# A change to a kernel

A Trainium2 kernel in Tile. Each change is traced through the code before it is run; then its result is given, and at the end why.

## The inputs

From the reference program:

~~~python
D_MODEL = 1024
BATCH = 1
SEQ = 1024
DEPTH = 2
CTX_LEN = 256
GRID_W = 64
N_MIXERS = 2
N_ATTN_LAYERS = (DEPTH + 1) // 2
N_SSD_LAYERS = DEPTH // 2
EPS = 1e-6
ATTN_HEAD_DIM = 64
ATTN_HEADS = D_MODEL // ATTN_HEAD_DIM
ATTN_KV_HEADS = 4
ATTN_GROUP = ATTN_HEADS // ATTN_KV_HEADS
ATTN_WIDTH = ATTN_HEADS * ATTN_HEAD_DIM
ATTN_KV_WIDTH = ATTN_KV_HEADS * ATTN_HEAD_DIM
ATTN_IN = 2 * ATTN_WIDTH + 2 * ATTN_KV_WIDTH
WINDOW = 128
BLOCK = 128
ROPE_BASE = 10000.0
SSD_WIDTH = 2 * D_MODEL
SSD_HEAD_DIM = 64
SSD_HEADS = SSD_WIDTH // SSD_HEAD_DIM
SSD_GROUPS = 8
SSD_HEADS_PER_GROUP = SSD_HEADS // SSD_GROUPS
SSD_STATE = 128
SSD_CONV = 5
SSD_CHUNK = 128
SSD_CONV_DIM = SSD_WIDTH + 2 * SSD_GROUPS * SSD_STATE
SSD_IN = SSD_WIDTH + SSD_CONV_DIM + 2 * SSD_HEADS
kernel_name = "hybrid_swa_ssd_diffusion_prefix"
_drawn_inputs = setup_inputs
def setup_inputs(seed: int = 0) -> dict:
    key = jax.random.key(seed)
    ks = jax.random.split(key, 20)
    f32 = jnp.float32
    nrm = lambda k, shape, s: jax.random.normal(k, shape, f32) * s
    dt0 = jnp.exp(jax.random.uniform(ks[12], (N_SSD_LAYERS, 2, SSD_HEADS), f32,
                                     math.log(1e-3), math.log(1e-1)))
    return {
        'x': nrm(ks[0], (BATCH, SEQ, D_MODEL), 1.0),
        'c': nrm(ks[1], (BATCH, D_MODEL), 1.0),
        'ctx': nrm(ks[2], (BATCH, CTX_LEN, D_MODEL), 1.0),
        'c_ctx': nrm(ks[3], (D_MODEL,), 1.0),
        'w_ada': nrm(ks[4], (DEPTH, D_MODEL, 3 * D_MODEL), 0.5 * D_MODEL ** -0.5),
        'b_ada': nrm(ks[5], (DEPTH, 3 * D_MODEL), 0.02),
        'attn_w_in': nrm(ks[6], (N_ATTN_LAYERS, D_MODEL, ATTN_IN), D_MODEL ** -0.5),
        'attn_sink': nrm(ks[7], (N_ATTN_LAYERS, ATTN_HEADS), 0.5),
        'attn_w_out': nrm(ks[8], (N_ATTN_LAYERS, ATTN_WIDTH, D_MODEL), ATTN_WIDTH ** -0.5),
        'ssd_w_in': nrm(ks[9], (N_SSD_LAYERS, D_MODEL, SSD_IN), D_MODEL ** -0.5),
        'ssd_conv_w': nrm(ks[10], (N_SSD_LAYERS, SSD_CONV, SSD_CONV_DIM), SSD_CONV ** -0.5),
        'ssd_conv_b': nrm(ks[11], (N_SSD_LAYERS, SSD_CONV_DIM), 0.02),
        'ssd_dt_bias': dt0 + jnp.log(-jnp.expm1(-dt0)),
        'ssd_a_log': jnp.log(jax.random.uniform(ks[13], (N_SSD_LAYERS, 2, SSD_HEADS), f32, 1.0, 16.0)),
        'ssd_d': 1.0 + nrm(ks[14], (N_SSD_LAYERS, SSD_HEADS), 0.1),
        'ssd_norm_w': 1.0 + nrm(ks[15], (N_SSD_LAYERS, SSD_WIDTH), 0.1),
        'ssd_w_out': nrm(ks[16], (N_SSD_LAYERS, SSD_WIDTH, D_MODEL), SSD_WIDTH ** -0.5),
        'final_norm_w': 1.0 + nrm(ks[17], (D_MODEL,), 0.1),
    }
def setup_inputs(seed=0):
    import zlib
    import numpy as np
    out = dict(_drawn_inputs(seed))
    spreads = {}
    factors = {'ctx': 3.868, 'attn_sink': 8.0, 'ssd_conv_b': 6.717, 'ssd_d': 4.949}
    for name, (base, spread) in spreads.items():
        noise = np.random.default_rng([zlib.crc32(name.encode()), seed]).standard_normal(out[name].shape)
        drawn = base * np.exp(spread * noise) if base else spread * noise
        out[name] = __import__('jax').numpy.asarray(drawn.astype(out[name].dtype))
    for name, factor in factors.items():
        out[name] = (out[name] * factor).astype(out[name].dtype)
    return out
~~~

## The kernel

This version passes the check below. Parts that the changes do not touch are left out, as marked.

~~~python
from collections import deque
from contextlib import ExitStack
import concourse.bass as bass
import concourse.tile as tile
from concourse import mybir
from concourse._compat import with_exitstack
from concourse.masks import make_identity
F32 = mybir.dt.float32
BF16 = mybir.dt.bfloat16
F32R = mybir.dt.float32r
AF = mybir.ActivationFunctionType
ALU = mybir.AluOpType
PSUM = bass.MemoryType.PSUM
DRAM = bass.MemoryType.DRAM
P = 128
D = 1024
KT = D // P
LAT = 1024
CTX = 256
EPS = 1e-6
# ... lines 21 to 28 left out
R = 4
# ... lines 30 to 34 left out
BUFS = dict(
    wr=2, wh=2, wl=2, arow=1, rr512=2, sqt=3, ut=3, ar=3, ah=2, al=2,
    pj=1, S=2, pt=2, pv=1,
    rope_b=2, qf=3, qh=3, ql=2, kHH=2, kLL=2, qs=2, sgt=2, sm=7, mx=2, nm=2, es=2, sums=2, ph=2, pl=2, co=1, ot=2,
    oraw=3, h1=2, h1k=8, wada=8, sqa=1,
    cacc=2, cctx=1, bT=2, cT=2, xn4=4, xn2=1, bn4=4, bn2=1, sz=2, xw=2, hf=2, hx=2, fd=2, bd=2, y2=1, xs=1, uT=2, pj2=2, psX=3, sk=2, dg=2,
)
VLAST = 0
G0 = 6
# ... lines 44 to 50 stand in the diff
OUT = 4 * 30 * 3 * N512
POST = 0.5
DTLATE = 40.0
LATE = 12.0
CLATE = 9.2, 10.6
PACE_S = 1.85
SEGS = (2.6, 2.4, 2.2, 2.25)
_STOP = None
class Queue:
    def __init__(self):
        self.q, self.late, self.now, self.lag = deque(), deque(), 0.0, 0.0
    def extend(self, steps):
        self.q.extend(steps)
    append = lambda self, step: self.q.append(step)
    def pop(self):
        if not self.q:
            self.late.popleft()[1]()
            return
        f = self.q.popleft()
        if isinstance(f, tuple):
            self.late = deque(sorted([*self.late, *((self.now + f[0], x) for x in f[1])], key=lambda v: v[0]))
        else:
            f()
    def run(self, cost):
        self.now += cost
        self.lag += cost
        while self.lag >= POST and self.q:
            self.pop()
            self.lag -= POST
        while self.late and self.late[0][0] <= self.now:
            self.late.popleft()[1]()
    def drain(self, n):
        while n and (self.q or self.late):
            self.pop()
# ... lines 85 to 87 left out
class Kernel:
    def __init__(self, ctx, tc, a, dump=None):
        self.ctx, self.tc, self.nc, self.a = ctx, tc, tc.nc, a
        self.dump = dump or {}
        self.n = 0
    def pool(self, name, bufs=1, space=None, ctx=None, side=None):
        kw = {} if side is None else {"side": side}
        if space is not None:
            kw["space"] = space
        if space != DRAM:
            kw["reuse_waits"] = "tile"
        return (ctx or self.ctx).enter_context(self.tc.tile_pool(name=name, bufs=bufs, **kw))
    def t(self, pool, shape, dt, tag, bufs=None):
        self.n += 1
        kw = {"bufs": bufs or BUFS.get(tag, 1)}
        return pool.tile(shape, dt, tag=tag, name=f"{tag}_{self.n}", **kw)
    def build(self):
# ... lines 105 to 110 left out
        self.ident = t(cp, [P, P], F32, "ident")
        make_identity(nc, self.ident)
        self.ones = t(cp, [P, P], F32, "ones")
        nc.vector.memset(self.ones, 1.0)
        self.eps = t(cp, [P, 1], F32, "eps")
        nc.vector.memset(self.eps, EPS)
        self.mhalf = t(cp, [P, 4], F32, "mhalf")
        nc.vector.memset(self.mhalf, -0.5)
        self.ptag = "aps"
        self.mod = [t(cp, [P, 24, 2], F32, f"mod{i}") for i in range(2)]
        self.h_d = [[t(self.dr, [P, n], F32, f"h{k}_{i}") for i, (_, n) in enumerate(TT)] for k in range(KT)]
        with ExitStack() as c1:
            self.load_cond(self.pool("cond", ctx=c1))
# ... lines 124 to 128 left out
        with ExitStack() as c1:
            self.psA = self.pool("psB", space=PSUM, ctx=c1)
            self.ptag = "pj2"
            self.layer1(c1)
    def load_cond(self, p):
# ... lines 134 to 140 left out
        nc.vector.scalar_tensor_tensor(cs, in0=th, scalar=1.0, in1=cc, op0=ALU.add, op1=ALU.mult)
        self.sel = t(cp, [P, 2], F32, "sel")
        nc.vector.tensor_reduce(self.sel, self.ident.rearrange("p (j r) -> p r j", r=32)[:, 0:2], axis=mybir.AxisListType.X, op=ALU.add)
# ... lines 144 to 146 left out
    def adaln_cols(self, blocks, pool, ps):
        nc, t = self.nc, self.t
        st = {}
# ... lines 150 to 157 left out
                    nc.tensor.matmul(st["ps"][32 * j : 32 * j + 32], self.cs[:, k, :], st[j], start=k == 0, stop=k == KT - 1)
        def fin():
            row = t(self.pq, [P, 512], F32, "qf")
            nc.scalar.copy(row, st["ps"])
            mt = t(ps, [P, 512], F32, "aps", 2)
            for j in range(4):
                nc.tensor.transpose(mt[:, j * P : (j + 1) * P], row[:, j * P : (j + 1) * P], self.ident)
            mv = mt.rearrange("p (j q c) -> p j q c", j=4, q=4)
            for q, (layer, n) in enumerate(blocks):
                m = self.mod[layer][:, n * 4 : n * 4 + 4, :]
                nc.vector.tensor_tensor(m, mv[:, :, q, :2], self.bada[:, layer, n * 4 : n * 4 + 4].unsqueeze(2).broadcast_to([P, 4, 2]), op=ALU.add)
                if n // 2 == 2 and layer == 0:
                    nc.vector.tensor_scalar_mul(m, m, 0.5)
        return [lambda k=k, q=q: step(k, q) for k in range(KT) for q in range(4)] + [fin]
    def split_w(self, raw, shape, eng=None, pool=None):
# ... lines 173 to 175 left out
        nc.scalar.copy(h, raw)
        l = self.t(pool, shape, F32R, "wl")
        (eng or nc.vector).tensor_tensor(l, raw, h, op=ALU.subtract)
# ... lines 179 to 183 left out
    def mm3(self, ps, pairs, first=True, last=True):
        n = len(pairs)
        for i, (lh, ll, rh, rl) in enumerate(pairs):
            self.nc.tensor.matmul(ps, lh, rh, start=first and i == 0, stop=False)
            self.nc.tensor.matmul(ps, lh, rl, start=False, stop=False)
            self.nc.tensor.matmul(ps, ll, rh, start=False, stop=last and i == n - 1)
# ... lines 190 to 193 left out
    def proj_h(self, pspool, ws, rH, rL, i, tag="pj", m=P):
        out = []
        for _ in self.proj_g(out, pspool, ws, rH, rL, i, tag, m):
            pass
        return out[0]
    def proj_g(self, out, pspool, ws, rH, rL, i, tag="pj", m=P, parts=1):
        n = TT[i][1]
        e = KT // len(ws)
        ps = self.t(pspool, [P, 1024 if tag == "S" else 512], F32, tag)
        out.append(ps)
        for q in range(parts):
            ks = range(q * KT // parts, (q + 1) * KT // parts)
            self.mm3(ps[:m, :n], [(ws[k // e][0][:, k % e, :m], ws[k // e][1][:, k % e, :m], rH[i][:, k, :], rL[i][:, k, :]) for k in ks], q == 0, q == parts - 1)
            if q < parts - 1:
                yield
    def rstd(self, pool, pspool, sq, n, width):
        nc = self.nc
        ps = self.t(pspool, [P, 512], F32, "pj")
        nc.tensor.matmul(ps[:, :n], self.ones, sq, start=True, stop=True)
        r = self.t(pool, [P, n], F32, "sqa")
        nc.scalar.activation(r, ps[:, :n], AF.Sqrt, bias=self.eps, scale=1.0 / width)
        nc.vector.reciprocal(r, r)
        return r
    def sumsq(self, pool, parts, n):
        nc = self.nc
        acc = self.t(pool, [P, n], F32, "sqa")
        for k, h in enumerate(parts):
            if k == 0:
                nc.scalar.activation(acc, h, AF.Square)
            else:
                s = self.t(pool, [P, n], F32, "sqt")
                nc.scalar.activation(s, h, AF.Square)
                nc.vector.tensor_add(acc, acc, s)
        return acc
    def alloc_u(self, i):
        self.uH[i] = self.t(self.up, [P, KT, TT[i][1]], F32R, f"uH{i}")
        self.uL[i] = self.t(self.up, [P, KT, TT[i][1]], F32R, f"uL{i}")
    def modulate(self, layer, h, r, i, k, pool=False):
        nc = self.nc
        c = 0 if i < 2 else 1
        m = self.mod[layer]
        sc, sh = m[:, 8 + k, c : c + 1], m[:, k, c : c + 1]
        uh, ul = self.uH[i][:, k, :], self.uL[i][:, k, :]
        if pool:
            nc.gpsimd.tensor_tensor(h, h, r, op=ALU.mult)
            nc.vector.tensor_scalar(out=h, in0=h, scalar1=sc, scalar2=sh, op0=ALU.mult, op1=ALU.add)
            nc.scalar.copy(uh, h)
            nc.vector.tensor_sub(ul, h, uh)
        else:
            nc.vector.scalar_tensor_tensor(h, in0=h, scalar=sc, in1=r, op0=ALU.mult, op1=ALU.mult)
            self.cast = nc.scalar.activation(uh, h, AF.Identity, bias=sh)
            return nc.vector.scalar_tensor_tensor(ul, in0=h, scalar=sh, in1=uh, op0=ALU.add, op1=ALU.subtract)
# ... lines 246 to 248 left out
    def layer0(self):
# ... lines 250 to 252 left out
        self.psA = self.pool("psA", space=PSUM, ctx=cps)
# ... lines 254 to 256 left out
        wvp = self.pool("wv", ctx=cw)
# ... lines 258 to 260 left out
        self.wp = self.pool("wq", ctx=cw)
        p = self.pq = self.pool("qp", ctx=cw)
        c0 = ExitStack()
        self.q_d = [[t(self.dr, [4, 2, HD, n], F32, f"q{j}_{i}") for i, (_, n) in enumerate(TT)] for j in range(KV)]
        self.sg_d = [[t(self.dr, [2, P, n], F32, f"sg{j}_{i}") for i, (_, n) in enumerate(TT)] for j in range(KV)]
        wk = self.norm0(c0, p)
        c0.close()
        ckv = ExitStack()
        kvp = self.pool("kv", ctx=ckv, side="right")
# ... lines 270 to 281 left out
        with ExitStack() as c1:
            BUFS.update(S=2, pj=1)
            self.psA = self.pool("psT", space=PSUM, ctx=c1)
            self.attention(c1, ckv)
            BUFS.update(pj=2)
    def rstd_c(self, pool, acc, n, width, size=512, rout=None, dout=None):
        nc, t, ps = self.nc, self.t, self.psA
        pn = t(ps, [P, 512], F32, self.ptag)
        for b in range(n // P):
            nc.tensor.matmul(pn[:, b : b + 1], acc[:, b * P : (b + 1) * P], self.ones[:, 0:1], start=True, stop=True)
        return self.rstd_n(pool, pn, n, width, size, rout, dout)
    def rstd_n(self, pool, pn, n, width, size=512, rout=None, dout=None):
        nc, t, ps = self.nc, self.t, self.psA
        nb = n // P
        rc = t(pool, [P, 4], F32, "rc", 2)[:, :nb]
        nc.scalar.activation(rc, pn[:, :nb], AF.Sqrt, bias=self.eps, scale=1.0 / width)
        nc.vector.reciprocal(rc, rc)
        dg = t(*(dout or (pool, [P, 512], F32, "sqt"))).rearrange("p (b n) -> p b n", b=4)[:, :nb]
        nc.vector.tensor_tensor(dg, self.ident.unsqueeze(1).broadcast_to([P, nb, P]), rc.unsqueeze(2).broadcast_to([P, nb, P]), op=ALU.mult)
        pr = t(ps, [P, 512], F32, self.ptag)
        nc.tensor.matmul(pr[:, :n], self.ones, dg.rearrange("p b n -> p (b n)"), start=True, stop=True)
        r = t(*(rout or (pool, [P, size], F32, f"rr{size}")))[:, :n]
        nc.scalar.copy(r, pr[:, :n])
        return r
    def norm0(self, c0, p):
        nc, t, a = self.nc, self.t, self.a
        ps, u, m = self.psA, self.up, self.mod[0]
        p1 = self.pool("n0", ctx=c0, side="right")
# ... lines 310 to 314 left out
        def fetch(dst, src):
            with self.tc.issue_after(queue[-1].ins) if queue else ExitStack():
                queue.append(nc.sync.dma_start(dst, src))
# ... lines 318 to 331 left out
        def load_tok(i, b):
            tok[i, b] = t(p1, [P, D], F32, "tok", 2)
# ... lines 334 to 338 left out
        st = {}
        def strips(k):
# ... lines 341 to 345 left out
            nc.scalar.copy(row, st[k][:, : 2 * P])
            st[k] = st[k], row
        def sums(k):
            x, row = st.pop(k)
            for j in range(2):
                nc.tensor.matmul(x[:, 256 + 2 * j : 258 + 2 * j], row[:, j * P : (j + 1) * P], self.sel, start=True, stop=True)
            nc.vector.tensor_tensor(mv[:, :, k], x[:, 256:260].rearrange("p (s c) -> p s c", s=2), bv[:, :, k].unsqueeze(2).broadcast_to([P, 2, 2]), op=ALU.add)
        def spread(i, rc, n):
            nb = n // P
            nc.gpsimd.tensor_tensor(rc[:, :nb], rc[:, :nb], self.mhalf[:, :nb], op=ALU.pow)
            dg = t(p1, [P, 512], F32, "sqt", 2).rearrange("p (b n) -> p b n", b=4)[:, :nb]
            nc.vector.tensor_tensor(dg, self.ident.unsqueeze(1).broadcast_to([P, nb, P]), rc[:, :nb].unsqueeze(2).broadcast_to([P, nb, P]), op=ALU.mult)
            pr = t(ps, [P, 512], F32, "aps")
            nc.tensor.matmul(pr[:, :n], self.ones, dg.rearrange("p b n -> p (b n)"), start=True, stop=True)
            rr[i] = t(p1, [P, n], F32, f"rr{i}")
            nc.scalar.copy(rr[i], pr[:, :n])
# ... lines 362 to 364 left out
        def mean(ss, n):
            nc.vector.tensor_scalar_add(ss[:, : n // P], ss[:, : n // P], EPS)
        for k in range(3):
            load(k)
        acc = t(p1, [P, 512], F32, "sqa", 1)
        nc.scalar.activation(acc, hs[0][0], AF.Square)
        for k in range(1, KT):
            sq = t(p1, [P, 512], F32, "sqt", 2)
            nc.scalar.activation(sq, hs[0][k], AF.Square)
            nc.vector.tensor_tensor(acc, acc, sq, op=ALU.add)
        pn = t(ps, [P, 512], F32, "aps")
        for b in range(4):
            nc.tensor.matmul(pn[:, b : b + 1], acc[:, b * P : (b + 1) * P], self.ones[:, 0:1], start=True, stop=True)
        rc = t(p1, [P, 4], F32, "ss", 3)
        nc.vector.tensor_scalar(out=rc, in0=pn[:, :4], scalar1=1.0 / D, scalar2=EPS, op0=ALU.mult, op1=ALU.add)
        spread(0, rc, 512)
        split(0)
        strips(0)
        sums(0)
        strips(1)
        sums(1)
        self.alloc_u(0)
        pj = [t(ps, [P, 512], F32, "pj") for _ in range(G0)]
        def gates(k, xs):
# ... lines 389 to 395 left out
            return self.tc.issue_after(mm.ins)
        x1 = [None] * 2
        wk = [[], []]
        ss1, ss2 = [t(p1, [P, 4], F32, "ss", 3) for _ in range(2)]
        for k in range(KT):
            op = self.modulate(0, hs[0][k], rr[0], 0, k)
# ... lines 402 to 410 left out
            if 3 <= k < 7:
                with self.tc.issue_after(self.cast.ins):
# ... lines 413 to 417 left out
            if k == 6:
                mean(ss1, 512)
                spread(1, ss1, 512)
            with gates(k, range(3, G0)):
                if k + 2 < KT:
                    sums(k + 2)
            if k == 5:
                with self.tc.issue_after(queue[-1].ins):
                    queue.append(self.load_rope(p, 0, LAT))
# ... lines 427 to 429 left out
        self.alloc_u(1)
        with self.tc.issue_after(op.ins):
            for k in range(4):
                self.modulate(0, hs[1][k], rr[1], 1, k)
# ... lines 434 to 439 left out
        for k in range(4, KT):
            with self.tc.issue_after(outs[k - 2].ins):
                self.modulate(0, hs[1][k], rr[1], 1, k)
        with self.tc.issue_after(outs[-1].ins):
# ... lines 444 to 446 left out
            spread(2, ss2, CTX)
            self.alloc_u(2)
            for k in range(KT):
                self.modulate(0, hs[2][k], rr[2], 2, k)
        return wk
    def rope(self, pool, ps, i, out):
        nc = self.nc
        s, n = TT[i]
        b = self.t(pool, [P, 512], F32, "rope_b")
        s -= self.rope_o
        nc.vector.tensor_mul(out, ps, self.cos[:, s : s + n])
        nc.vector.stream_shuffle(b, ps, mask=[(j + 16) % 32 for j in range(32)])
        nc.gpsimd.tensor_tensor(b, b, self.sin[:, s : s + n], op=ALU.mult)
        nc.vector.tensor_add(out, out, b)
    def load_rope(self, p, s, n):
        self.rope_o = s
        self.cos = self.t(p, [P, n], F32, "cos")
# ... lines 464 to 470 stand in the diff
        l = t(p, [P, n], F32R, "ql")
        h = t(p, [P, n], F32R, "qh")
# ... lines 473 to 486 stand in the diff
            nc.sync.dma_start(self.q_d[x // 2][i][2 * (x % 2) + e, 1 - z], l[e * HD : (e + 1) * HD, :].bitcast(F32))
    def g_out(self, p, pj, x, i):
        nc, t = self.nc, self.t
        n = TT[i][1]
        th = t(p, [P, 512], F32, "qf")[:, :n]
        nc.scalar.activation(th, pj[:, :n], AF.Tanh, scale=0.5)
        op = nc.vector.scalar_tensor_tensor(th, in0=th, scalar=1.0, in1=pj[:, :n], op0=ALU.add, op1=ALU.mult)
        nc.sync.dma_start(self.sg_d[x // 2][i][x % 2], th)
        return op
    def q_step(self, p, w, x, i):
        self.q_out(p, self.proj_h(self.psA, w, self.uH, self.uL, i), x, i)
    def g_step(self, p, w, x, i):
        self.g_out(p, self.proj_h(self.psA, w, self.uH, self.uL, i), x, i)
    def qkvg(self, p, wk, wvp):
        nc, t, a = self.nc, self.t, self.a
        ps = self.psA
        nc.gpsimd.dma_start(self.mask, a["mask"])
        nc.sync.dma_start(self.sink, a["sink"].broadcast_to([P, HEADS]))
# ... lines 505 to 507 left out
        kh_d = [[t(self.dr, [P, n], F32, f"k{x}_{i}") for i, (_, n) in enumerate(TT)] for x in range(2)]
        wv = [self.load_w(a["wv"][q // 2, :, q % 2 * 512 : q % 2 * 512 + 512], 2, 256, pool=wvp, eng=nc.gpsimd) for q in range(4)]
        def kproj(x, i):
            s, n = TT[i]
            h, l = self.qk(p, self.proj_h(ps, wk[x], self.uH, self.uL, i), i)
# ... lines 513 to 517 left out
        def vproj(b):
# ... lines 519 to 524 left out
            nc.scalar.copy(v[:, b, :, :HD], pv)
# ... lines 526 to 528 left out
                kproj(x, i)
            if not VLAST:
                for b in range(s // P, (s + n) // P):
                    vproj(b)
        for b in range(NB if VLAST else 0):
            vproj(b)
        ada = []
        for blocks in ([(0, 4), (0, 5), (1, 0), (1, 1)], [(1, n) for n in range(2, 6)]):
            ada += self.adaln_cols(blocks, wvp, ps)
        def fill(m):
# ... lines 539 to 545 stand in the diff
                self.q_step(p, w, x, i)
                fill(n[x % 2 * 2 + (i == 0)])
        for x in range(8):
            w = self.load_halves(a["wg"][x])
            for i in (2, 0) if x >= G0 else (2,):
                self.g_step(p, w, x, i)
                fill(n[x % 2 * 2 + (i == 0)])
        fill(len(ada))
    def att_front(self, p, x, i, j, b):
        nc, t = self.nc, self.t
        ps = self.psA
# ... lines 557 to 573 left out
        sums = t(p, [P, R], F32, "sums")
        sms = []
        for r in range(R):
# ... lines 577 to 583 left out
            nc.vector.tensor_tensor_reduce(out=sm[:, :W], in0=Sv, in1=self.mask[:, m0 : m0 + W], scale=-SCALE, scalar=self.nsink[:, 4 * j + r : 4 * j + r + 1],
                                           op0=ALU.add, op1=ALU.min, accum_out=nm[:, r : r + 1])
            nc.scalar.activation(sm[:, :W], sm[:, :W], AF.Exp, bias=nm[:, r : r + 1], scale=-1.0, accum_out=sums[:, r : r + 1])
            sms.append(sm)
        es = t(p, [P, R], F32, "es")
        nc.gpsimd.tensor_tensor(es, nm, self.sink[:, 4 * j : 4 * j + 4], op=ALU.add)
        nc.scalar.activation(es, es, AF.Exp)
        nc.gpsimd.tensor_tensor(sums, sums, es, op=ALU.add)
        rs = t(p, [P, 2, 2, HD], F32, "rs", 2)
        nc.vector.reciprocal(sums, sums)
        nc.gpsimd.tensor_copy(rs, sums.rearrange("p (x e) -> p e x", e=2).unsqueeze(3).broadcast_to([P, 2, 2, HD]))
        return j, b, i, o, kb, sms, sg, rs
    def att_back(self, p, st, oH, oL, tick):
        nc, t = self.nc, self.t
        ps = self.psA
        j, b, i, o, kb, sms, sg, rs = st
        pv = t(ps, [P, 512], F32, "pv")
        for x, bb in enumerate(kb):
            pt = t(ps, [P, R, P], F32, "pt")
            for r in range(R):
                nc.tensor.transpose(pt[:, r, :], sms[r][:, x * P : (x + 1) * P], self.ident)
            ph = t(p, [P, R * P], F32R, "ph")
            pl = t(p, [P, R * P], F32R, "pl")
            ptf = pt.rearrange("p r n -> p (r n)")
            nc.scalar.copy(ph, ptf)
            nc.vector.tensor_sub(pl, ptf, ph)
            nc.tensor.matmul(pv, self.v[:, bb, j, :], ph, start=x == 0, stop=False)
            mm = nc.tensor.matmul(pv, self.v[:, bb, j, :], pl, start=False, stop=x == len(kb) - 1)
            self.last.append(mm.ins)
            tick()
        pt = t(ps, [P, 512], F32, "pt")
        for e in range(2):
            nc.tensor.transpose(pt[:, e * P : (e + 1) * P], rs[:, e].rearrange("p x d -> p (x d)"), self.ident)
        nc.vector.tensor_mul(sg, sg, pt[:, : 2 * P].rearrange("p (a n) -> p a n", a=2))
        co = t(p, [HD, 512], F32, "co")
        nc.scalar.copy(co, pv[HD:, :])
        ot = t(p, [P, 2, P], F32, "ot")
        for e in range(2):
            nc.vector.tensor_add(ot[e * HD : (e + 1) * HD].rearrange("p a n -> p (a n)"), pv[:HD, e * 256 : (e + 1) * 256], co[:, e * 256 : (e + 1) * 256])
        nc.gpsimd.tensor_tensor(ot, ot, sg, op=ALU.mult)
        oh = oH[i][:, 2 * j : 2 * j + 2, o : o + P]
        nc.scalar.copy(oh, ot)
        nc.gpsimd.tensor_tensor(oL[i][:, 2 * j : 2 * j + 2, o : o + P], ot, oh, op=ALU.subtract)
# ... lines 627 to 635 stand in the diff
        self.load_rope(pq, 512, 512)
        oH, oL = [None] * 3, [None] * 3
        self.qz = [t(p, [P, R, P], F32R, f"qz{z}") for z in range(2)]
        for z in range(2):
            nc.vector.memset(self.qz[z][(1 - z) * HD : (2 - z) * HD].bitcast(F32), 0.0)
        def qg1(src, out, x):
            w = self.load_halves(a[src][x], nc.gpsimd)
# ... lines 643 to 649 stand in the diff
            st = {}
            def late_half(m):
                raw = t(self.pa, [P, 4, P], F32, "ph")
                nc.sync.dma_start(raw, a["wo"][m][:, 512:].rearrange("p (k c) -> p k c", k=4))
                h, l = [t(self.pa, [P, 640], F32R, "sm")[:, :512].rearrange("p (k c) -> p k c", k=4) for _ in range(2)]
                nc.scalar.copy(h, raw)
                nc.gpsimd.tensor_tensor(l, raw, h, op=ALU.subtract)
                return h, l
            def one(m):
                if i == 1:
                    w = [self.load_w(a["wo"][m][:, :512], 4, eng=nc.gpsimd), late_half(m)]
                else:
                    w = self.load_halves(a["wo"][m], nc.gpsimd)
                yield
                p = self.po
                h1 = t(self.o1, [P, n], F32, "h1k") if i == 1 else t(p, [P, n], F32, "h1")
                if i == 1:
                    st[m] = h1
                nc.sync.dma_start(h1, self.xin(i)[m * P : (m + 1) * P, :])
                out = []
                yield from self.proj_g(out, ps, w, oH, oL, i, "S" if i == 1 and m % 3 else "pj", parts=1 if i == 1 else PARTS)
                pj = out[0]
                nc.vector.scalar_tensor_tensor(h1, in0=pj[:, :n], scalar=self.mod[0][:, 16 + m, c : c + 1], in1=h1, op0=ALU.mult, op1=ALU.add)
                nc.sync.dma_start(self.h_d[m][i], h1)
                if m == 0:
                    st["acc"] = t(p, [P, n], F32, "sqa")
                    nc.scalar.activation(st["acc"], h1, AF.Square)
                else:
                    sq = t(p, [P, n], F32, "ut")
                    nc.scalar.activation(sq, h1, AF.Square)
                    if i == 1 and m == KT - 1:
                        st["sq"] = sq
                    else:
                        nc.gpsimd.tensor_tensor(st["acc"], st["acc"], sq, op=ALU.add)
            def rstd_last(p):
                dtp = self.dt_tile0()
                self.chain = next(x for x in reversed(nc.cur_bb.bb.instructions) if x.engine == mybir.EngineType.PE)
                pn = t(ps, [P, 512], F32, "pt")
                def some(k):
                    for _ in range(k):
                        with self.tc.issue_after(self.chain):
                            next(dtp)
                some(6)
                for b in range(4):
                    for x, y in enumerate((st["acc"], st["sq"])):
                        with self.tc.issue_after(self.chain):
                            self.chain = nc.tensor.matmul(pn[:, b : b + 1], y[:, b * P : (b + 1) * P], self.ones[:, 0:1], start=x == 0, stop=x == 1).ins
                some(10)
                rc = t(p, [P, 4], F32, "rc")
                nc.vector.tensor_scalar(out=rc, in0=pn[:, :4], scalar1=1.0 / D, scalar2=EPS, op0=ALU.mult, op1=ALU.add)
                nc.gpsimd.tensor_tensor(rc, rc, self.mhalf, op=ALU.pow)
                dg = t(p, [P, n], F32, "ut").rearrange("p (b n) -> p b n", b=4)
                nc.vector.tensor_tensor(dg, self.ident.unsqueeze(1).broadcast_to([P, 4, P]), rc.unsqueeze(2).broadcast_to([P, 4, P]), op=ALU.mult)
                pr = t(ps, [P, 512], F32, "pt")
                with self.tc.issue_after(self.chain):
                    self.chain = nc.tensor.matmul(pr, self.ones, dg.rearrange("p b n -> p (b n)"), start=True, stop=True).ins
                some(8)
                next(dtp, None)
# ... lines 708 to 735 stand in the diff
            while done[i] < (total[i] if flush else min(total[i], -(-total[i] * seen[i] // count[i]))):
                with self.tc.high_priority(offset=-300), self.tc.issue_after(self.last[max(-len(self.last), -PACE)]):
                    if cur is None:
                        cur = nxt or fill[i].pop(0)()
                        if nxt is None:
                            next(cur)
                        nxt = None
                        src = next((fill[y] for y in (2, 0, 1)[(2, 0, 1).index(i) :] if fill[y]), None)
                        if src:
                            nxt = src.pop(0)()
# ... lines 746 to 751 stand in the diff
            if oH[i] is None:
                if i == 1:
                    i = 0
                    tick(True)
                    i = 1
                    cq.close()
                    self.po = self.pool("op", ctx=c0)
                n = TT[i][1]
                oH[i] = t(self.up, [P, KT, n], F32R, f"uH{i}")
                oL[i] = t(self.up, [P, KT, n], F32R, f"uL{i}")
            if x + AHEAD < len(units):
# ... lines 763 to 768 stand in the diff
        self.cdt = ExitStack()
        self.pdt = self.pool("dtp", ctx=self.cdt, side="right")
        with ExitStack() as c1:
            self.o1 = self.pool("o1", ctx=c1, side="right")
            self.dt_setup()
            steps = [f() for f in out_steps(1)]
            ahead = 2
            for x in steps[:ahead]:
                next(x)
            for n, x in enumerate(steps[:-1]):
                if n + ahead < len(steps) - 1:
# ... lines 780 to 786 stand in the diff
        if "u1" in self.dump:
            for i, (s, n) in enumerate(TT):
                self.dump_split("u1", self.uH[i], self.uL[i], i, n, s)
    def layer1(self, c0):
        with ExitStack() as c1:
            self.ssd(c1)
    def ssd_consts(self, p):
        nc, t, a = self.nc, self.t, self.a
        ps = self.psA
        NT = NCH + NCC
# ... lines 797 to 805 left out
        nc.sync.dma_start(self.dsk, a["ssd_d"].broadcast_to([P, 32]))
# ... lines 807 to 814 left out
        self.before = t(p, [P, P], mybir.dt.int32, "before")
        nc.vector.memset(self.before, 1)
        nc.gpsimd.affine_select(out=self.before, in_=self.before, pattern=[[-1, P]], compare_op=ALU.is_gt, fill=0, base=0, channel_multiplier=1)
    def dt_setup(self):
# ... lines 819 to 822 left out
        wr = t(q, [P, KT, 64], F32, "wdtr")
        nc.sync.dma_start(wr, a["w_dt"].rearrange("p (k c) -> p k c", k=KT))
        h, l = [t(q, [P, KT, 64], F32R, x) for x in ("wdth", "wdtl")]
        nc.scalar.copy(h, wr)
# ... lines 827 to 838 left out
        nc.scalar.copy(w["h"], raw)
        nc.vector.tensor_sub(w["l"], raw, w["h"])
    def dt_part(self, pj, tokens, n, lo):
        for k in range(KT):
            for y, (w, u) in enumerate(((0, self.uH), (0, self.uL), (1, self.uH))):
                self.nc.tensor.matmul(pj[:64, :n], self.wdt[w][:, k, :], tokens(u, k), start=k + y == 0, stop=k == KT - 1 and y == 2)
                yield n * N512 / 512
# ... lines 846 to 848 left out
    def dt_context(self):
        pj = self.t(self.psA, [P, 512], F32, "pt")
        for _ in self.dt_part(pj, lambda u, k: u[2][:, k, :], CTX, 512):
            pass
        for d in range(2):
            for f in range(2):
                self.dt_quad(pj[:, f * P : f * P + P], d, f, P, 512)
    def dt_tile0(self):
        pj = self.t(self.psA, [P, 512], F32, "pj")
        for k in range(KT):
            for y, (w, u) in enumerate(((0, self.uH), (0, self.uL), (1, self.uH))):
                self.chain = self.nc.tensor.matmul(pj[:64], self.wdt[w][:, k, :], u[0][:, k, :], start=k + y == 0, stop=k == KT - 1 and y == 2).ins
                yield
        for d in range(2):
            self.dt_quad(pj, d, 0, 512, 0)
    def dt_latent(self):
        for f in range(1, 2):
            pj = self.t(self.psA, [P, 512], F32, "psX")
            yield from self.dt_part(pj, lambda u, k: u[f][:, k, :], 512, 0)
            for d in range(2):
                self.dt_quad(pj, d, f, 512, 0)
    def dt_chain(self):
# ... lines 871 to 874 left out
        nc.vector.scalar_tensor_tensor(w1, in0=dt, scalar=-1.0, in1=dt, op0=ALU.mult, op1=ALU.min)
# ... lines 876 to 882 left out
        nc.vector.scalar_tensor_tensor(w1, in0=w4, scalar=1.0, in1=w1, op0=ALU.add, op1=ALU.mult)
        nc.vector.scalar_tensor_tensor(w1, in0=w1, scalar=0.5, in1=w3, op0=ALU.mult, op1=ALU.add)
# ... lines 885 to 889 left out
        nc.vector.scalar_tensor_tensor(dt, in0=dt, scalar=0.0, in1=w1, op0=ALU.max, op1=ALU.add)
# ... lines 891 to 893 left out
        nc.vector.tensor_scalar(out=da, in0=dt, scalar1=self.al, scalar2=None, op0=ALU.mult)
        nc.vector.tensor_tensor_scan(out=acs[:64], data0=keep[:64], data1=da[:64], initial=0.0, op0=ALU.mult, op1=ALU.add)
        nc.vector.tensor_tensor_scan(out=acs[64:, ::-1], data0=keep[64:, ::-1], data1=da[64:, ::-1], initial=0.0, op0=ALU.mult, op1=ALU.add)
# ... lines 897 to 905 left out
        nc.vector.tensor_sub(dd.rearrange("p (c n) -> p c n", n=P), tot.unsqueeze(2).broadcast_to([P, 5, P]), av)
# ... lines 907 to 915 left out
        def spread():
            ps = self.psA
            for b in range(5):
                sl = slice(b * P, (b + 1) * P)
                pt = t(ps, [P, 4, 2, 2, 32], F32, "psX")
                for x, y in enumerate((dd, acs, dt, ln)[: 1 if b == 4 else 4]):
                    nc.tensor.transpose(pt[:, x].rearrange("p d f h -> p (d f h)"), y[:, sl], self.ident)
                if b == 4:
                    nc.scalar.copy(self.dtdec[:, 8:10, :].rearrange("p f (d h) -> p d f h", d=2), pt[:, 0])
                else:
                    c = slice(b, b + 5, 4)
                    nc.scalar.copy(self.dtdec[:, c, :].rearrange("p f (d h) -> p d f h", d=2), pt[:, 0])
                    nc.scalar.copy(self.eacs[:, c, :].rearrange("p f (d h) -> p d f h", d=2), pt[:, 1])
                    nc.scalar.copy(self.dtb[:, c, :], pt[:, 2, 1])
                    nc.scalar.copy(self.vf[:, c, :], pt[:, 3, 0])
                    nc.vector.tensor_sub(self.vo[:, c, :], pt[:, 3, 1], self.vf[:, c, :])
            nc.sync.dma_start(self.eal, self.eal_d.broadcast_to([P, 64, NCH + NCC]))
        return spread
    def taps(self, x, raw, acc, lo, hi, n):
        nc = self.nc
        steps = [lambda: nc.scalar.activation(acc[:, lo:hi], raw[:, lo:hi], AF.Identity, scale=self.cw[:, x, 2:3], bias=self.cb[:, x : x + 1])]
        def tap(j):
            a, b = max(lo, 2 - j), min(hi, n + 2 - j)
            nc.vector.scalar_tensor_tensor(acc[:, a:b], in0=raw[:, a + j - 2 : b + j - 2], scalar=self.cw[:, x, j : j + 1], in1=acc[:, a:b], op0=ALU.mult, op1=ALU.add)
        return steps + [lambda j=j: tap(j) for j in (0, 1, 3, 4)]
    def silu(self, raw, acc):
        nc = self.nc
        return [lambda: nc.scalar.activation(raw, acc, AF.Tanh),
                lambda: nc.vector.scalar_tensor_tensor(acc, in0=raw, scalar=1.0, in1=acc, op0=ALU.add, op1=ALU.mult)]
    def pin(self, first):
        traced = self.nc.cur_bb.bb.instructions
        start = next(k for k in reversed(range(len(traced))) if traced[k] is first) + 1
        last = None
        for i in traced[start:]:
            if i.engine == mybir.EngineType.PE:
                if last is not None:
                    self.tc.add_manual_dep(i, last.name, mybir.DependencyInfo(mybir.DependencyClass.NoSync, mybir.DependencyReason.DATA), reason="pin")
                last = i
    def front(self, g, st, post, first=None):
        nc, t, a = self.nc, self.t, self.a
        ps, p, pf = self.psA, self.ps_, self.pf
        uH, uL = self.uH, self.uL
        def weights(src, kt, cols):
# ... lines 959 to 961 left out
            def high():
                w["h"] = t(self.wp, [P, kt, cols], F32R, "wh")
                nc.scalar.copy(w["h"], raw)
            def low():
                w["l"] = t(self.wp, [P, kt, cols], F32R, "wl")
                nc.vector.tensor_sub(w["l"], raw, w["h"])
            w["steps"] = [high, low]
            return w
        def need(w):
            while "l" not in w:
                post.pop()
# ... lines 973 to 976 left out
        def natural(raw, acc, dst, o, n, late=LATE):
            steps = []
            def tr(lo, hi):
# ... lines 980 to 982 left out
                for x in range(lo, hi):
                    nc.tensor.transpose(raw[:, x * P : (x + 1) * P], acc[:, x * P : (x + 1) * P], self.ident)
            def ev(d, lo, hi):
                nc.scalar.copy(d[:, :, o : o + P], raw[:, lo * P : hi * P].rearrange("p (c n) -> p c n", n=P))
            for d, lo, hi in dst:
                steps.append(lambda lo=lo, hi=hi: tr(lo, hi))
                steps.append(lambda d=d, lo=lo, hi=hi: ev(d, lo, hi))
            return [(late, steps[::2] + steps[1::2])]
        tiles = [(16 + g, "bT"), (2 * g, 0), (2 * g + 1, 1), (24 + g, "cT")]
        st["xn"] = [t(p, [P, 4, R * HP], F32, "xn4") for _ in range(2)] + [t(p, [P, NCC, R * HP], F32, "xn2")]
        st["bn"] = [t(p, [P, 4, NST], F32, "bn4") for _ in range(2)] + [t(p, [P, NCC, NST], F32, "bn2")]
        st["sz"] = []
        loads = [wx(x) for x, _ in tiles] + [wz(0), wz(1)]
# ... lines 996 to 999 left out
        if g == 0:
# ... lines 1001 to 1003 left out
            raws = [t(ps, [P, LAT], F32, "pj2") for _ in range(2)]
# ... lines 1005 to 1027 left out
        for n, (x, kind) in list(enumerate(tiles))[skip:]:
# ... lines 1029 to 1033 left out
            acc = t(pf, [P, LAT], F32, "cacc") if nat and kind != "bT" else t(p, [P, LAT], F32, kind)
# ... lines 1035 to 1082 left out
    def ssd(self, c0):
        nc, t, a = self.nc, self.t, self.a
        ps = self.psA
# ... lines 1086 to 1166 left out
        def inter(n, st, cur):
            g, c = divmod(n, NCH)
            cs = slice(c * P, (c + 1) * P)
            po = t(ps, [P, 512], F32, "psX")
# ... lines 1171 to 1215 left out
        st = {}
# ... lines 1217 to 1263 left out
        with ExitStack():
            for g in range(G):
                nst = {}
                if g < G - 1:
                    work, total = self.front(g + 1, nst, post, st.get("next")), FRONT
                else:
# ... lines 1270 to 1272 left out
                    work, total = self.ssd_out(self.pool("out", ctx=c0, side="right"), [(p, [P, 2, 512], F32, "xn4")] * 4, p, ps2, post), OUT * 0.85
# ... lines 1274 to 1289 left out
                for c in range(NCH):
                    n = g * NCH + c
                    def fill(x):
# ... lines 1293 to 1332 left out
        for _ in work:
            pass
    def ssd_out(self, p, spare, sp, sc, post):
        nc, t, a = self.nc, self.t, self.a
        ps = self.psA
# ... lines 1338 to 1386 left out
        def load():
            if len(ws) < len(pairs):
# ... lines 1389 to 1394 left out
                def low():
# ... lines 1396 to 1404 left out
        def split():
            n = put[0]
            if n < len(feats):
# ... lines 1408 to 1415 left out
                def low():
# ... lines 1417 to 1429 left out
        for _ in range(2):
# ... lines 1431 to 1475 left out
        acc = t(sp, [P, LAT], F32, "cT")[:, :512]
# ... lines 1477 to 1486 left out
        def finish(i, sq):
            pn = t(ps, [P, 512], F32, "psX")
# ... lines 1489 to 1492 left out
            rc = t(p, [P, 4], F32, "rc", 2)[:, :2]
# ... lines 1494 to 1497 left out
            pr = t(ps, [P, 512], F32, "psX")[:, :256]
# ... lines 1499 to 1543 left out
def body(ctx, tc, a, dump=None):
# ... lines 1545 to 1563 left out
    def tiles(w, cols=P):
# ... lines 1565 to 1585 left out
    d["wo"] = tiles(i["attn_w_out"][0][perm])
# ... lines 1587 to 1620 left out
~~~

## The check

Each version is built for the chip and then run in the instruction-level simulator with its race detector on. The run must end, and the outputs must be finite and agree with the reference within bounds. A version can fail by a data race, a semaphore race, a deadlock, NaN or inf, wrong values, a read of memory that it has not written, or a refusal by the build. The simulator fills memory that was never written with NaN and refuses most reads of bytes that still belong to an earlier tile. Tile gives a tile its slot at its first write; tiles of one tag take their slots in the order in which the code first writes them, while other ready work may be reordered; a deadlock over slots is found when the kernel is built.

## Change 1, to the kernel above

~~~diff
--- before.py
+++ after.py
@@ -44,7 +44,7 @@
 AHEAD = 1
 PACE = 4
 PARTS = 8
-SLACK = (0, 0, 0)
+SLACK = (0, -2, 0)
 QC = 5
 N512, N256 = 0.229, 0.120
 FRONT = 4 * 48 * N512 + 3 * 24 * N256 + 8 * 24 * N256
@@ -464,7 +464,7 @@
         self.sin = self.t(p, [P, n], F32, "sin")
         self.nc.sync.dma_start(self.cos, self.a["cos"][:, s : s + n])
         return self.nc.sync.dma_start(self.sin, self.a["sin"][:, s : s + n])
-    def qk(self, p, pj, i):
+    def qk(self, p, pj, i, low=None):
         nc, t = self.nc, self.t
         n = TT[i][1]
         f = t(p, [P, 512], F32, "qf") if i < 2 else None
@@ -473,14 +473,14 @@
         if i < 2:
             self.rope(p, pj, i, f)
             nc.scalar.copy(h, f)
-            nc.vector.tensor_sub(l, f, h)
+            (low or nc.vector).tensor_tensor(l, f, h, op=ALU.subtract)
         else:
             nc.scalar.copy(h, pj[:, :n])
             nc.vector.tensor_sub(l, pj[:, :n], h)
         return h, l
-    def q_out(self, p, pj, x, i):
+    def q_out(self, p, pj, x, i, low=None):
         nc = self.nc
-        h, l = self.qk(p, pj, i)
+        h, l = self.qk(p, pj, i, low)
         z = (x // 2) % 2
         for e in range(2):
             nc.sync.dma_start(self.q_d[x // 2][i][2 * (x % 2) + e, z], h[e * HD : (e + 1) * HD, :].bitcast(F32))
@@ -539,7 +539,7 @@
             for f in ada[:m]:
                 f()
             del ada[:m]
-        n = [3, 3, 3, 2]
+        n = [4, 3, 4, 3]
         for x in range(8):
             w = self.load_halves(a["wq"][x])
             for i in (2, 0):
@@ -627,9 +627,9 @@
     def attention(self, c0, ckv):
         nc, t, a = self.nc, self.t, self.a
         ps = self.psA
-        p = self.pa = self.pool("att", ctx=c0)
         BUFS.update(wr=2, wh=3, wl=3, sqt=2)
         self.wp = self.pool("wo", ctx=c0)
+        p = self.pa = self.pool("att", ctx=c0)
         cq = ExitStack()
         pq = self.pool("qp1", ctx=cq)
         BUFS.update(qf=2, rope_b=1, qh=1, ql=1)
@@ -643,7 +643,10 @@
             yield
             pj = []
             yield from self.proj_g(pj, ps, w, self.uH, self.uL, 1, parts=PARTS)
-            out(pq, pj[0], x, 1)
+            if out == self.q_out:
+                out(pq, pj[0], x, 1, nc.gpsimd)
+            else:
+                out(pq, pj[0], x, 1)
         def out_steps(i):
             s, n = TT[i]
             c = 0 if i < 2 else 1
@@ -708,28 +711,50 @@
                 r = t(p, [P, n], F32, "ut")
                 nc.scalar.copy(r, pr)
                 return r
+            def rescale(r):
+                for k in range(KT):
+                    h = t(self.po, [P, n], F32, "h1")
+                    nc.sync.dma_start(h, self.h_d[k][i])
+                    self.modulate(1, h, r, i, k)
+                    yield
             def fin():
                 yield
-                p = self.po
-                r = rstd_last(p) if i == 1 else self.rstd(p, ps, st["acc"], n, D)
+                r = rstd_last(self.po)
                 self.alloc_u(i)
                 for k in range(KT):
-                    if i == 1:
-                        h = st[k]
-                    else:
-                        h = t(p, [P, n], F32, "h1")
-                        nc.sync.dma_start(h, self.h_d[k][i])
-                    self.modulate(1, h, r, i, k)
-            return [lambda m=m: one(m) for m in range(KT)] + [fin]
+                    self.modulate(1, st[k], r, i, k)
+            def sums():
+                yield
+                nb = n // P
+                pn = t(ps, [P, 512], F32, "pj")
+                for b in range(nb):
+                    nc.tensor.matmul(pn[:, b : b + 1], st["acc"][:, b * P : (b + 1) * P], self.ones[:, 0:1], start=True, stop=True)
+                rc = st["rc"] = t(self.po, [P, 4], F32, "rc")[:, :nb]
+                nc.vector.tensor_scalar(out=rc, in0=pn[:, :nb], scalar1=1.0 / D, scalar2=EPS, op0=ALU.mult, op1=ALU.add)
+                nc.gpsimd.tensor_tensor(rc, rc, self.mhalf[:, :nb], op=ALU.pow)
+            def spread():
+                yield
+                pr = t(ps, [P, 512], F32, "pj" if i == 2 else "pt")
+                for b in range(n // P):
+                    nc.tensor.matmul(pr[:, b * P : (b + 1) * P], st["rc"][:, b : b + 1].broadcast_to([P, P]), self.ident, start=True, stop=True)
+                r = t(self.po, [P, n], F32, "ut")
+                nc.scalar.copy(r, pr[:, :n])
+                self.alloc_u(i)
+                side.append(rescale(r))
+            return [lambda m=m: one(m) for m in range(KT)] + ([fin] if i == 1 else [sums, spread])
         pr = [lambda x=x: qg1("wq", self.q_out, x) for x in range(8)] + [lambda x=x: qg1("wg", self.g_out, x) for x in range(8)]
-        fill = {2: pr[:QC], 0: pr[QC:], 1: out_steps(2) + out_steps(0)}
-        total = {2: QC * PARTS, 0: (16 - QC) * PARTS, 1: 16 * PARTS + 2}
+        o2, o0 = out_steps(2), out_steps(0)
+        fill = {2: pr[:QC], 0: pr[QC:], 1: o2[:9] + o0[:1] + o2[9:] + o0[1:9]}
+        total = {2: QC * PARTS, 0: (16 - QC) * PARTS, 1: 16 * PARTS + 3}
         units = [(i, j, b) for i, blocks in ((2, range(8, 10)), (0, range(0, 4)), (1, range(4, 8))) for b in blocks for j in range(KV)]
         nkb = lambda b: 2 if b >= 8 else 2 + min(b + 2, 8) - max(b - 1, 0)
         count = {i: sum(nkb(u[2]) for u in units if u[0] == i) - SLACK[i] for i in range(3)}
         seen, done = [0, 0, 0], [0, 0, 0]
-        self.last = []
+        self.last, side = [], []
         cur = nxt = None
+        def aside():
+            if side and next(side[0], "end") == "end":
+                side.pop(0)
         def tick(flush=False):
             nonlocal cur, nxt
             seen[i] += 1
@@ -746,6 +771,7 @@
                             next(nxt)
                     if next(cur, "end") == "end":
                         cur = None
+                    aside()
                 done[i] += 1
         pend = [self.att_front(p, x, *units[x]) for x in range(AHEAD)]
         for x, (i, j, b) in enumerate(units):
@@ -763,6 +789,8 @@
                 pend.append(self.att_front(p, x + AHEAD, *units[x + AHEAD]))
             self.att_back(p, pend.pop(0), oH, oL, tick)
         tick(True)
+        while side:
+            aside()
         ckv.close()
         self.cf = ExitStack()
         self.pf = self.pool("front", ctx=self.cf, side="right")
@@ -780,7 +808,15 @@
                     next(steps[n + ahead])
                 for _ in x:
                     pass
-            self.dt_context()
+                late = next(x for x in reversed(nc.cur_bb.bb.instructions) if x.engine == mybir.EngineType.PE)
+                if n == 0:
+                    for x in [o0[9]()] * 2:
+                        next(x, None)
+                if n == 4:
+                    with self.tc.issue_after(late):
+                        self.dt_context()
+                for _ in range(3):
+                    aside()
             for _ in steps[-1]:
                 pass
         BUFS.update(wr=2, wh=2, wl=2)
~~~

### Trace

1. The hunks in order.
 - `SLACK` becomes `(0, -2, 0)`, which alters `count[1]`.
 - `qk` and `q_out` gain `low`, an engine for the low-part subtract (tags `qf`, `qh`, `ql`).
 - `n = [4, 3, 4, 3]` sets how many `ada` steps each `fill` takes.
 - Pool `wo` opens before pool `att`.
 - `qg1` passes `nc.gpsimd` for the q columns.
 - `fin` shrinks to i=1. New `rescale` (tag `h1`), `sums` (`pj`, `rc`) and `spread` (`pj` or `pt`, `ut`, `uH`/`uL`) replace it for i=2 and i=0.
 - `fill[1]`, `total[1]`, `side` and `aside` are new.
 - The dt loop runs `o0[9]`, calls `dt_context` at n==4, and calls three `aside()` per trip.

2. Pacing. Units with i=1 have b=4..7, and `nkb` gives 5, 5, 5, 4. That is 19, times 4 heads is 76, and minus -2 is 78. `seen[1]` reaches 76, so ceil(131*76/78)=128 steps are due. Are the rest lost? The final `tick(True)` has i=1 and uses `total[i]`, so all 131 run.

3. Does 131 match the generators? A primed `one` with 8 parts needs 8 `next` calls: 7 yields and the end. `sums` and `spread` need one each. The list is `o2[:9]` (64+1), `o0[:1]` (8), `o2[9:]` (1), `o0[1:9]` (56+1), which totals 131. No pop from an empty list occurs, and no generator is left half run.

4. `(low or nc.vector).tensor_tensor(l, f, h, op=ALU.subtract)`. In the changed call, i is 1, so `f` is the SBUF tile `qf`, not PSUM. The Trainium skill bars GpSimd only from PSUM, and all three operands are SBUF. The kernel already writes F32R from GpSimd in `late_half`. `kproj` passes no `low` and stays on VectorE. `out == self.q_out` compares bound methods of the same object and is true for the q entries; `g_out` has no fifth argument and does not receive one.

5. `ada` has 2*(32+1)=66 steps. The q loop now takes 7 per x, 56 in all, and the g loop the rest. `fin` takes a `qf` slot and a second `aps` beside `st["ps"]`. The two blocks run one after the other, so at most two `aps` are live. `fill(len(ada))` still ends the list before `mod[1]` is read.

6. Swapping the pools changes addresses. `BUFS.update(wr=2, wh=3, wl=3, sqt=2)` still precedes every tile in them, and the total is the same. The new code adds no tag to pool `op`, since `h1`, `sqa`, `ut` and `rc` were all there.

7. Lifetime of `acc` (`sqa`, one slot). Could the o0 accumulator need the slot while o2's is unread? o2's is read by `sums` at `o2[8]`. o0's first write is at the end of `o0[0]`, which comes next. i=1's `acc` is written in the dt loop, after `o0[8]` was emitted within `fill[1]`. The order closes it.

8. `rc` has one slot as well. o2's is written in `o2[8]` and last read in `o2[9]`; o0's is written in `o0[8]` and last read in `o0[9]` at n==0; `rstd_last` then writes its own. The three do not overlap.

9. `sums` arithmetic. Stationary is `acc[:, b*P:(b+1)*P]`, moving is `ones[:, 0:1]`, so out[token] is the sum over partitions. Several `start=True` matmuls hit one bank. The Trainium skill's PSUM page says `first_mm` clears bits, not data, over the bank, and disjoint columns with no later accumulation keep their values. VectorE then forms mean + EPS from PSUM into SBUF, and GpSimd raises to -0.5 in SBUF with `mhalf[:, :nb]`, where nb is 2 or 4. Legal.

10. `spread` arithmetic. `matmul(pr[:, b*P:(b+1)*P], rc[:, b:b+1].broadcast_to([P, P]), ident)`: lhsT[k, m]=rc[k, b], so out[m, t]=sum over k of rc[k, b]*ident[k, t]=rc[t, b], on every partition. That is the row of rstd that the old ones-by-diagonal product gave, and K, M and N are 128. The stationary operand has element step 0 in its free dimension. The Trainium skill's SBUF page fixes only the partition step, and its weight-load range for steps includes 0. Both operands are F32. No rule that refuses it appears, though it is a new form of operand here.

11. PSUM slots in `psT`: `S` 2x2 banks, `pj` 1, `pt` 2, `pv` 1, which is 8. i=2's `pn` and `pr` use `pj` between ones whose `pj` is read by the final `scalar_tensor_tensor`. Each is released by a VectorE or ScalarE read that needs nothing later. o0's `pr` takes `pt` after the attention is over; `dt_context` and `rstd_last` take theirs later. `rstd_last` holds `pn` and then `pr`, two `pt`. No cycle.

12. `h1` with two slots, shared by `rescale` and `one`. After `o2[9]`, the same trip runs `aside` with k=0. Then `o0[1]` allocates its `h1` with part 0, and k=1 follows; parts 1..6 carry k=2..7, and part 7 ends the generator. Could k=2 wait on the `h1` that `o0[1]` holds to its last part? k=0 and k=1 release after `modulate`, which depends on its loaded `h`, `r`, `mod[1]`, `uH2` and `uL2`. One slot therefore keeps circulating. `issue_after` adds edges only on the engine of the instruction it names, here the PE, so it orders no DMA behind these.

13. `alloc_u(2)` takes the single `uH2` slot from `oH[2]`. Its last readers are the matmuls of `o2[0..7]`, emitted before `o2[9]`. `alloc_u(0)` in `o0[9]` comes after all `o0` matmuls. The `qg1` readers use index 1 only and are flushed by `tick(True)` with i=0. `one` reads the lists `oH` and `oL`, which `alloc_u` does not touch.

14. `rescale` reads `self.h_d[k][i]`, a DRAM tile written by every `one(k)` of that i beforehand; Tile orders read after write. `ut` has three slots: `r` and a few `sq`. o0's `r` ends at n==2, well before `st["sq"]`, `dg` and the final `r` take theirs.

15. dt loop. `[o0[9]()] * 2` is one generator twice: prime, then run, with default `None`. It appends `rescale`. Trips n=0, 1, 2 run k=0..2, 3..5, then 6, 7 and the end. `x` is rebound, but `for _ in x` is already past. The old `dt_context` stood after the loop; now it runs once at n==4 and reads `u[2]`. `while side: aside()` has finished it, and `dt_setup` came before. `dt_tile0` reads `u[0]` in `steps[-1]`, after k=7. Both are fully written.

16. `rstd_last` takes its `chain` from the latest PE instruction, now `one(7)`'s matmul. It is an ordering edge only; the data waits are Tile's.

17. Forecast. Every count, slot and producer traced above closes. The riskiest new access is the step-0 stationary `rc[:, b:b+1].broadcast_to([P, P])`, closed by the product in step 10; next is the shared `h1` slots, closed by `modulate` releasing each one. A pass is expected.

Verdict before the run: it passes the check (chance of passing: 86 in 100).

### Result

The version passed the check.

## Why change 1 passed

A near version deadlocked:

~~~text
DeadlockException: Deadlock detected!
Tile pj_1777_7183 (needed by I-7184, InstMatmult from kernel.py::187) is waiting for a slot of tag 'pj' of pool 'psT' (bufs=1); all of that tag's slots are held by pj_1762_7146.
Tile sqa_1763_7149 (needed by I-7150, InstTensorCopy from kernel.py::741) is waiting for a slot of tag 'sqa' of pool 'op' (bufs=1); all of that tag's slots are held by sqa_1752_7121.
Tile wh_1774_7177 (needed by I-7178, InstTensorCopy from kernel.py::176) is waiting for a slot of tag 'wh' of pool 'wo' (bufs=3); all of that tag's slots are held by wh_1757_7136, wh_1760_7142, wh_1771_7171.
[cut]
~~~

From that version to this one:

~~~diff
--- before.py
+++ after.py
@@ -738,5 +738,5 @@
                 for b in range(n // P):
                     nc.tensor.matmul(pr[:, b * P : (b + 1) * P], st["rc"][:, b : b + 1].broadcast_to([P, P]), self.ident, start=True, stop=True)
-                r = t(self.po, [P, n], F32, "sqa")
+                r = t(self.po, [P, n], F32, "ut")
                 nc.scalar.copy(r, pr[:, :n])
                 self.alloc_u(i)
@@ -816,6 +816,6 @@
                     with self.tc.issue_after(late):
                         self.dt_context()
-                aside()
-                aside()
+                for _ in range(3):
+                    aside()
             for _ in steps[-1]:
                 pass
~~~

The easiest place to break is `spread` for context tile 2, where `r` took a slot. `pr` holds the only `pj` slot until `nc.scalar.copy(r, pr[:, :n])` runs. `fill[1]` places `o0[:1]` before `o2[9:]`, so `st["acc"]` of tile 0 already holds the single `sqa` slot of pool `op`, and its last readers are in the later `sums` of `o0`. Here `r = t(self.po, [P, n], F32, "ut")` takes a tag with three slots, whose `sq` tiles are freed by each add into `acc`, so the copy can run.

The near version used `"sqa"`. Its message shows the cycle. sqa_1763_7149, wanted by an InstTensorCopy, waits on sqa_1752_7121, likely the tile 0 accumulator. pj_1777_7183, wanted by an InstMatmult, waits on pj_1762_7146, likely `pr`, named just before `r`. That matmul likely belongs to `o0[1]`, which must run before `sums` frees the accumulator. The full `wh` slots look like a consequence. The rule, one slot and first writes in code order, comes from the message and the check's text. Nothing was run on a chip. The second hunk, three `aside()` per trip of the dt loop in place of two, is not named in the printed part of the message.

The trace in hindsight. The forecast was right. Steps 7 and 11 came closest: 7 ordered the accumulators on `sqa`, and 11 saw `pr` in `pj`, but neither asked which slot the copy out of `pr` needs. Step 14 counted `ut`'s three slots, mainly for tile 0.
Step 10 errs twice, once in a fact and once in its support. "the old ones-by-diagonal product" was, for tiles 2 and 0, `self.rstd(p, ps, st["acc"], n, D)`, a ones matmul on `acc` followed by Sqrt. "its weight-load range for steps includes 0" cites a range the Trainium skill gives for fast weight load, which excludes FP32; these operands are F32.
The result settles, for the build and simulator only, the step-0 stationary operand, which step 17 ranked riskiest. Step 5's `aps` count rested partly on left-out lines.

To carry over. When work is interleaved, for each copy that frees a one-slot PSUM tile, find the slot its destination needs and whether that slot's holder ends only after later users of the same PSUM tag.
